# A change to a kernel

A Trainium2 kernel in raw Bass. Each change is traced through the code before it is run; then its result is given, and at the end why.

## The inputs

From the reference program:

~~~python
D_MODEL = 1024
BATCH = 1
SEQ = 512
DEPTH = 2
N_MIXERS = 3
BLOCK = 128
ROPE_THETA = 500000.0
ROPE_FRAC = 4
EPS = 1e-6
NEG_INF = -1e30
A_HEADS = 8
A_QK_DIM = 128
A_ROPE_DIM = A_QK_DIM // ROPE_FRAC
A_NOPE_DIM = A_QK_DIM - A_ROPE_DIM
A_V_DIM = 128
A_KV_RANK = 256
IDX_HEADS = 16
IDX_DIM = 64
TOPK_MAX = 256
B_HEADS = 16
B_KV_HEADS = 4
B_HEAD_DIM = 64
B_WINDOW = 128
C_HEADS = 8
C_HEAD_DIM = 128
C_BRANCHES = ((128, 1), (512, 4), (2048, 16))
MEM_LEN = 256
MEM_HEADS = 4
MEM_HEAD_DIM = 64
MEM_WIDTH = MEM_HEADS * MEM_HEAD_DIM
D_FF = 2816
CONV_WIDTH = 3
MIX_WIDTH = 1024
OUT_IN = MIX_WIDTH + MEM_WIDTH
A_SPLITS = (A_HEADS * A_QK_DIM, A_KV_RANK, A_ROPE_DIM, IDX_HEADS * IDX_DIM, IDX_DIM, IDX_HEADS, MEM_WIDTH)
B_SPLITS = (B_HEADS * B_HEAD_DIM, B_KV_HEADS * B_HEAD_DIM, B_KV_HEADS * B_HEAD_DIM, MEM_WIDTH)
C_SPLITS = (C_HEADS * C_HEAD_DIM, C_HEADS * C_HEAD_DIM, C_HEADS * C_HEAD_DIM, MEM_WIDTH)
N_A = len(range(0, DEPTH, N_MIXERS))
EXPAND = 2
def setup_inputs(seed=0):
    out = dict(first_inputs(seed))
    for name, value in second_inputs(seed + 1).items():
        if name != "x":
            out[name + "_2"] = value
    return out
def setup_inputs(seed=0):
    import zlib
    import numpy as np
    out = dict(_drawn_inputs(seed))
    spreads = {}
    factors = {'g_mem': 8.0,
     'a_kv_norm': 6.797,
     'b_sinks': 5.94,
     'f_conv_b': 2.875,
     'a_norm_2': 5.295,
     'kv_norm_2': 64.0,
     'cmp_pos_k_2': 58.858,
     'cmp_pos_v_2': 30.176,
     'b_norm_2': 64.0,
     'final_norm_2': 29.799,
     'g_ffn': 3.87}
    for name, (base, spread) in spreads.items():
        noise = np.random.default_rng([zlib.crc32(name.encode()), seed]).standard_normal(out[name].shape)
        drawn = base * np.exp(spread * noise) if base else spread * noise
        out[name] = __import__('jax').numpy.asarray(drawn.astype(out[name].dtype))
    for name, factor in factors.items():
        out[name] = (out[name] * factor).astype(out[name].dtype)
    return out
~~~

## The kernel

This version passes the check below. Parts that the changes do not touch are left out, as marked.

~~~python
import concourse.bass as bass
from concourse import mybir
from contextlib import ExitStack
P = 128
S = 512
D = 1024
DT = D // P
NB = S // P
CB = 8
CW = CB * P
MEM = 256
FT = 2816 // P
CT = 2048 // P
DOWN_CHUNKS = -(-FT // CB)
EPS = 1e-6
NEG = -1e30
TAKEN = -3e38
TOPK = 128
NCMP = 32
FPAD = 544
TWO_PI = 6.283185307179586
PI_HI = 6.28125
PI_LO = TWO_PI - PI_HI
ROUNDER = 12582912.0
STAGES = [("mem", 8), ("afront", 4), ("idx", 8), ("aq", 16), ("amem", 2), ("aout", 16), ("up0", 2 * FT),
# ... lines 26 to 28 left out
CH, NCHUNKS = {}, 0
# ... lines 30 to 32 left out
TILES = [("mem", 8), ("afront", 4), ("idx", 8), ("aq", 24), ("amem", 2), ("aout", 8), ("up0", 2 * FT), ("down0", 8),
# ... lines 34 to 39 left out
ROPES = [("krope", 1), ("kidx", 1), ("idx", 8), ("aq", 8), ("bk", 2), ("bq", 8), ("nk_s", 2), ("nk_w", 2),
# ... lines 41 to 45 left out
NORMS = [("mem", 8), ("amix", 8), ("ckv", 2), ("affn", 8), ("bmix", 8), ("bffn", 8), ("final1", 8), ("conv", 8),
         ("kv2", 8), ("q2", 8), ("final2", 8)]
NQ = {name: q for q, (name, _) in enumerate(NORMS)}
PLAIN = ("final1", "final2")
SBASE = [sum(k for n, k in NORMS[:q] if n not in PLAIN) for q in range(len(NORMS) + 1)]
RESIDUALS = {name: DT * k for k, name in enumerate(("aout", "down0", "bout", "down1", "cout", "nout"))}
NBASE = [sum(k for _, k in NORMS[:q]) for q in range(len(NORMS) + 1)]
TURNS = [("memv", 4), ("widx", 1), ("bv", 2), ("cmpv", 1), ("nv_s", 2), ("nv_w", 2), ("gates", 1)]
TN, _t = {}, 0
for _name, _count in TURNS:
    TN[_name] = _t
    _t += _count
class Attention:
    def __init__(self, name, tiles, units, branches, chunks, dv, scale, first_score, first_unit, first_tile, first_pass,
                 out0):
        self.name, self.tiles, self.chunks, self.dv, self.scale = name, tiles, chunks, dv, scale
        self.units = [(hh, b, branch) for branch in branches for hh, b in units]
        self.first_score, self.first_unit, self.first_tile, self.out0 = first_score, first_unit, first_tile, out0
        self.first_pass, self.passes, self.m, self.n = first_pass, len(branches), len(units), len(self.units)
        self.ahead = 3 if self.m == 8 else 2
        self.at_scale, self.at_turn, self.at_gate, self.at_hi, self.at_lo = (1, 2, 3, 4, 5) if self.m == 8 else (
            0, 1, 1, 2, 3)
        self.at_query = {"aq": 1, "nq": 9}.get(name, 2)
    def split(self, u):
        return u // self.m, u % self.m
    def region(self, u):
        hh, b, _ = self.units[u]
        return b * (P // self.dv) + hh
    def keys(self, j):
        _, b, branch = self.units[j]
        if branch == "mem":
            return 0, MEM
        if branch == "band":
            return (0, P) if b == 0 else ((b - 1) * P, 2 * P)
        if branch == "cmp":
            return 0, NCMP
        return 0, (b + 1) * P
IDX_UNITS = [(hh, b) for hh in range(2) for b in range(1, NB)]
IDX_SCORES = 8 * len(IDX_UNITS)
def _attentions():
    made, score, unit, tile, done = {}, IDX_SCORES, 0, 0, 0
    pair = [(hh, b) for hh in range(2) for b in range(NB)]
    for name, tiles, units, branches, chunks, dv, dim, out0 in (
            ("aq", 8, [(0, b) for b in range(NB)], ["topk"], 2, 128, 128, 0),
            ("amem", 2, pair, ["mem"], 1, 64, 64, 8), ("bq", 8, pair, ["band"], 1, 64, 64, 0),
            ("bmem", 2, pair, ["mem"], 1, 64, 64, 8), ("nq", 8, pair, ["cmp", "slc", "win"], 1, 64, 64, 0)):
        made[name] = Attention(name, tiles, units, branches, chunks, dv, float(dim) ** -0.5, score, unit, tile, done,
                               out0)
        n = tiles * len(units) * len(branches)
        score, unit, tile, done = score + n, unit + n, tile + tiles, done + tiles * len(branches)
    return made
ATT = _attentions()
VECS = [("g_mix", 16), ("g_ffn", 16), ("g_mem", 8), ("g_final", 8), ("a_norm", 8), ("kv_norm", 8), ("b_norm", 8),
        ("final_norm", 8), ("a_kv_norm", 2), ("f_conv_w", 2 * 3 * FT), ("f_conv_b", 2 * FT), ("a_conv_w", 3 * CT),
        ("sinks", 16), ("pos_k", 18), ("pos_v", 18)]
VC, NVEC = {}, 0
# ... lines 102 to 104 left out
CONSTS = [("ident", P), ("causal", S), ("band", 2 * P), ("cmp", NB * NCMP), ("half", 2), ("inv128", 1), ("sgn128", 1),
          ("inv64", 1), ("sgn64", 1), ("rowvalid", 1)]
CC, NCONST = {}, 0
# ... lines 108 to 110 left out
SHUF128 = [(i + 16) % 32 for i in range(32)]
SHUF64 = [(i + 8) % 16 if i < 16 else i for i in range(32)]
class At:
    def __init__(self, base, i=0, per=0):
        assert per % 2 == 0
        self.v = base + i * per if per else base
        self.par = base % 2
        self.half = base // 2 + i * (per // 2) if per else base // 2
        self.args = (base, i, per)
    def __add__(self, k):
        return At(self.args[0] + k, *self.args[1:])
class Links:
    def __init__(self, eng, sem):
        self.eng, self.sem, self.n, self.shift = eng, sem, 0, 0
    def mark(self, instruction):
        self.n += 1
        instruction.then_inc(self.sem, 1)
    def catch(self):
        self.eng.wait_ge(self.sem, self.shift + self.n)
    def __call__(self, instruction):
        self.mark(instruction)
        self.catch()
    def begin(self, i, per):
        self.shift, self.at = i * per, self.n
    def end(self, per, trips):
        assert self.n - self.at == per, (self.n - self.at, per)
        self.n, self.shift = self.at + per * trips, 0
def build(nc, wstream, xin, memin, posin, vecin, cstin, tab2in, out):
    f32, f32r, i32 = mybir.dt.float32, mybir.dt.float32r, mybir.dt.int32
    ALU, ACT = mybir.AluOpType, mybir.ActivationFunctionType
    ds = bass.ds
    place = [-(-nc.sbuf_base // 32) * 32]
    def put(name, cols, dt=f32, at=None):
        if at is None:
            at, place[0] = place[0], place[0] + -(-4 * cols // 32) * 32
            assert place[0] <= nc.sbuf_top, (name, place[0] - nc.sbuf_top)
        return nc.alloc_sbuf_tensor_at(name, [P, cols], dt, offset=at)
# ... lines 148 to 152 left out
    tab64 = put("tab64", 2 * S)
# ... lines 154 to 158 left out
    KB = 1024
# ... lines 160 to 165 left out
    o_sb, qraw, rtmp = put("o_sb", S, at=sc0 + 12 * KB), put("qraw", S, at=sc0 + 14 * KB), put("rtmp", S, at=sc0 + 16 * KB)
    qs, qn = put("qs", 2 * S, at=sc0 + 18 * KB), put("qn", 2 * S, at=sc0 + 22 * KB)
# ... lines 168 to 175 left out
    half = FT * S * 4
# ... lines 177 to 182 left out
    a_k, a_v = put("a_k", 2 * S, at=g0 + 20 * KB), put("a_v", 2 * S, at=g0 + 24 * KB)
    c_hi, c_lo = put("c_hi", 2 * S, f32r, at=g0 + 28 * KB), put("c_lo", 2 * S, f32r, at=g0 + 32 * KB)
    kidx, tab128 = put("kidx", 2 * S, at=g0 + 36 * KB), put("tab128", 2 * S, at=g0 + 40 * KB)
# ... lines 186 to 205 left out
    def V(name, k=0):
        return vec[:, VC[name] + k:VC[name] + k + 1]
    def VD(name, k):
        return vec[:, ds(k + VC[name], 1)]
    def C(name, k=0, n=1):
        return cst[:, CC[name] + k:CC[name] + k + n]
    def causal(b):
        return C("causal", (NB - 1 - b) * P, (b + 1) * P)
    def ST(k, par):
        return stats[:, 2 * k + par:2 * k + par + 1]
    MX, NEGM = range(2)
    def of_pass(tile, g, r, n=1):
        return tile[:, (g % 2) * 8 + r:(g % 2) * 8 + r + n]
    with ExitStack() as ctx:
        def sem(name):
            return ctx.enter_context(nc.semaphore(name))
        def bank(name):
            return ctx.enter_context(nc.psum_tensor(name, [P, 512], f32))
# ... lines 224 to 228 left out
        ld = {n: sem(f"loaded_{n}") for n in ("mem", "x", "vec", "cst", "pos", "tab2")}
# ... lines 230 to 247 left out
        roped = sem("roped")
# ... lines 249 to 262 left out
        def _(sp):
            sp.dma_start(memT[:, :], memin).then_inc(ld["mem"], 16)
            sp.dma_start(vec[:, :], vecin).then_inc(ld["vec"], 16)
            sp.dma_start(cst[:, :], cstin).then_inc(ld["cst"], 16)
# ... lines 267 to 277 left out
        NORM = {
# ... lines 279 to 284 left out
        SUMS = [ps[0], ps[1], pt[0], pt[1]]
        def settle(eng):
            eng.sem_inc(settled, 1)
        def sl(start, n):
            return slice(start, start + n) if isinstance(start, int) else ds(start, n)
        def attention_tiles(eng, ph, tile, links=None, per=0):
            tile(ph, 0, 0)
            trips = ph.tiles // 2 - 1
            if trips:
                with eng.Fori(0, trips) as i:
                    if links:
                        links.begin(i, per)
                    tile(ph, i, 1)
                    tile(ph, i, 2)
                if links:
                    links.end(per, trips)
            tile(ph, 0, ph.tiles - 1)
        def later(ph, i, j, u):
            if u < ph.n:
                return i, j, u
            if isinstance(i, int) and j == ph.tiles - 1:
                return None
            return i, j + 1, u - ph.n
        def before(ph, i, j, p):
            if p:
                return i, j, p - 1
            if isinstance(i, int) and j == 0:
                return None
            return i, j - 1, ph.passes - 1
        def unit_of(ph, i, j, u):
            return ph.first_unit + (i * 2 + j) * ph.n + u
        def pass_of(ph, i, j, p):
            return ph.first_pass + (i * 2 + j) * ph.passes + p
        def bank_of(ph, j, p):
            return (j * ph.passes + p) % 2
        def more(ph, i, j):
            return not (isinstance(i, int) and j == ph.tiles - 1)
        def next_chunk(ph, i, j, c):
            return At(CH[ph.name] + (j + 1) * ph.chunks + c, i, 2 * ph.chunks)
        def next_tile(ph, i, j, k):
            per = 3 if ph.name == "aq" else ph.chunks
            return At(TL[ph.name] + (j + 1) * per + k, i, 2 * per)
        @block.gpsimd
        def _(pool):
# ... lines 329 to 332 left out
            def inverse_root(name):
                q = NQ[name]
                pool.wait_ge(var_ready, q + 1)
                nc.gpsimd.tensor_tensor(r4[:, :], v4[:, :], mhalf[:, :], ALU.pow).then_inc(rs_ready, 1)
# ... lines 337 to 341 left out
            inverse_root("bmix")
            pool.wait_ge(roped, RP["nk_s"] + 1)
            pool.dma_start(tab64[:, :], tab2in).then_inc(ld["tab2"], 16)
            for name in ("bffn", "final1", "conv"):
                inverse_root(name)
# ... lines 347 to 357 left out
        def _(act):
            act.sem_inc(sq_used, 2)
            def split_hi(c):
                if isinstance(c.v, int) and c.v >= NCHUNKS:
                    return
                act.wait_ge(chunk_loaded[c.par], c.half * 16 + 16)
                act.wait_ge(chunk_used, c.v + 1)
                nc.scalar.activation(w_hi[:, c.par * CW:(c.par + 1) * CW], raw[:, c.par * CW:(c.par + 1) * CW],
                                     ACT.Copy).then_inc(hi_ready, 1)
            def take(dst, t, c, n=S, func=ACT.Copy, scale=1.0, rows=slice(0, P)):
                act.wait_ge(chunk_used, c.v + 3)
                nc.scalar.activation(dst, pj[t.par][rows, 0:n], func, scale=scale).then_inc(pj_free[t.par], 1)
            def norm(name, waits):
                src, n, _, _, hi, _ = NORM[name]
# ... lines 372 to 380 left out
                if hi is None:
                    return
                for m in range(k):
                    s = SBASE[q] + m
                    act.wait_ge(hf_ready, s + 1)
                    nc.scalar.activation(hi[:, m * n:(m + 1) * n], hf[:, (s % 2) * S:(s % 2) * S + n],
                                         ACT.Copy).then_inc(hhi_ready, 1)
            def after(name):
                return lambda m: (x_ready, RESIDUALS[name] + m + 1)
            def turn(t, c, number, dst, src, n=S, func=ACT.Copy, scale=1.0):
                take(vraw[:, 0:n], t, c, n)
                act.wait_ge(v_turned, number + 1)
                return nc.scalar.activation(dst, src, func, scale=scale)
            def bank3(number, lo, n):
                return pt[number % 2][:, :].rearrange("p (b c) -> p b c", b=NB)[:, :, lo:lo + n]
            def query(ph, i, j, first=False):
                c, t = next_chunk(ph, i, j, 0), next_tile(ph, i, j, 0)
                par = (j + 1) % 2
                split_hi(c + 2)
                if ph.units[0][2] == "mem":
                    take(qs[:, par * S:(par + 1) * S], t, c)
                else:
                    r = RP[ph.name] + 1 + j + i * 2
                    act.wait_ge(roped, r + 1)
                    dst = qn[:, par * S:(par + 1) * S] if ph.name == "nq" else qraw[:, :]
                    take(dst, t, c)
                if ph.name == "aq":
                    split_hi(c + 3)
                    take(a_k[0:96, par * S:(par + 1) * S], t + 1, c + 1, rows=slice(0, 96))
                    take(a_v[:, par * S:(par + 1) * S], t + 2, c + 1)
            def softmax(ph, i, j, u):
                at = later(ph, i, j, u)
                if at is None:
                    return
                i, j, u = at
                a = unit_of(ph, i, j, u)
                par = u % 2
                w = ph.keys(u)[1]
                p, _ = ph.split(u)
                g, r = bank_of(ph, j, p), ph.region(u)
                act.wait_ge(max_ready, a + 1)
                act.wait_ge(p_turned, a + 1)
                if ph.name == "bq":
                    h = (i * 2 + j) * 2 + ph.units[u][0]
                    settle(act)
                    nc.scalar.activation(of_pass(esink, g, r), nsink[:, sl(h, 1)], ACT.Exp, scale=-1.0,
                                         bias=ST(NEGM, par))
                nc.scalar.activation(p_sb[:, par * S:par * S + w], s_sb[:, par * S:par * S + w], ACT.Exp,
                                     scale=ph.scale, bias=ST(NEGM, par),
                                     accum_out=of_pass(lsum, g, r)).then_inc(exp_done, 1)
            def bring(ph, i, j, u):
                a = unit_of(ph, i, j, u)
                par = u % 2
                w = ph.keys(u)[1]
                act.wait_ge(p_turned, a + 3)
                act.wait_ge(pv_done, a + 1)
                rows = slice(0, min(w, P))
                n = max(w, P)
                nc.scalar.activation(pT[rows, par * S:par * S + n], pt[par][rows, 0:n],
                                     ACT.Copy).then_inc(pT_ready, 1)
            def output_hi(ph, i, j):
                t = i * 2 + j
                o = (ph.out0 + t) * S
                if ph.name == "nq":
                    act.wait_ge(y_ready, t + 1)
                    src = ysb
                else:
                    act.wait_ge(o_turned, ph.first_tile + t + 1)
                    src = po[bank_of(ph, j, ph.passes - 1)]
                settle(act)
                nc.scalar.activation(G_hi[:, sl(o, S)], src[:, :], ACT.Copy).then_inc(out_hi, 1)
            def tile(ph, i, j):
                for u in range(ph.n):
                    p, v = ph.split(u)
                    bring(ph, i, j, u)
                    if u == ph.at_query and more(ph, i, j):
                        query(ph, i, j)
                    softmax(ph, i, j, u + 2)
                    last = before(ph, i, j, p)
                    if v == ph.at_hi and p == 0 and last:
                        output_hi(ph, *last[:2])
            def attention(name):
                ph = ATT[name]
                query(ph, 0, -1)
                softmax(ph, 0, 0, 0)
                softmax(ph, 0, 0, 1)
                attention_tiles(act, ph, tile)
                output_hi(ph, 0, ph.tiles - 1)
            def splits(stage, per, trips):
                with act.Fori(0, trips) as i:
                    for k in range(per):
                        split_hi(At(CH[stage] + k + 2, i, per))
            def feed_forward(l):
                up, base = CH[f"up{l}"], TL[f"up{l}"]
                with act.Fori(0, FT) as i:
                    split_hi(At(up + 2, i, 2))
                    t = At(base, i, 2)
                    act.wait_ge(pj_free[t.par], t.half + 2)
                    nc.scalar.activation(fb[:, :], fa[:, :], ACT.Silu).then_inc(act_ready, 1)
                    split_hi(At(up + 3, i, 2))
                    t = At(base + 1, i, 2)
                    act.wait_ge(pj_free[t.par], t.half + 2)
                    settle(act)
                    nc.scalar.activation(G_hi[:, ds(i * S, S)], fc[:, :], ACT.Copy).then_inc(g_hi_ready, 1)
# ... lines 485 to 497 left out
            for k, tab in enumerate((tab64, tab128)):
                act.wait_ge(angle_ready, k + 1)
                nc.scalar.activation(tab[:, S:2 * S], ang[:, :], ACT.Sin)
                nc.scalar.activation(tab[:, 0:S], turns[:, :], ACT.Sin).then_inc(sin_ready, 1)
            norm("amix", lambda m: (ld["x"], 16))
            for k in range(4):
# ... lines 504 to 507 left out
                elif k == 2:
                    act.wait_ge(roped, RP["krope"] + 1)
                    take(qraw[:, :], t, c)
                    act.wait_ge(v_turned, TN["widx"] + 1)
                    nc.scalar.activation(widx[:, :].rearrange("p (b c) -> p b c", b=NB), bank3(TN["widx"], 0, 16),
                                         ACT.Copy, scale=1024.0 ** -0.5)
                else:
                    act.wait_ge(roped, RP["kidx"] + 1)
                    take(qraw[:, :], t, c)
            tk = TL["afront"]
            act.wait_ge(roped, RP["idx"] + 1)
            norm("ckv", lambda m: (pj_free[(tk + m) % 2], (tk + m) // 2 + 2))
            def idx_query(i, j):
                c, t = At(CH["idx"] + 1 + j, i, 2), At(TL["idx"] + 1 + j, i, 2)
                split_hi(c + 2)
                act.wait_ge(roped, RP["idx"] + 1 + j + i * 2 + 1)
                take(qraw[:, :], t, c)
            def idx_tile(i, j, more):
                t = i * 2 + j
                for u, (hh, b) in enumerate(IDX_UNITS):
                    s = t * len(IDX_UNITS) + u
                    w = (b + 1) * P
                    act.wait_ge(score_done, s + 1)
                    act.wait_ge(idx_added, s + 1)
                    nc.scalar.activation(s_sb[:, (u % 2) * S:(u % 2) * S + w], ps[u % 2][:, 0:w],
                                         ACT.Relu).then_inc(score_taken, 1)
                    if u == 1 and more:
                        idx_query(i, j)
# ... lines 536 to 547 left out
            for k in range(2):
                c, t = At(CH["bfront"] + k), At(TL["bfront"] + k)
                split_hi(c + 2)
                act.wait_ge(roped, RP["bk"] + k + 1)
                take(qraw[:, :], t, c)
            for k in range(2):
# ... lines 554 to 564 left out
            with act.Fori(0, CT) as i:
# ... lines 566 to 571 left out
                split_hi(c + 5)
                act.wait_ge(pj_free[(t + 3).par], (t + 3).half + 2)
                settle(act)
                nc.scalar.activation(G_hi[:, ds(i * S, S)], fg[:, :], ACT.Copy).then_inc(g_hi_ready, 1)
# ... lines 576 to 580 left out
            for k in range(4):
# ... lines 582 to 588 left out
                take(fraw[0:64, S:2 * S], t, c, rows=slice(64, P))
                act.wait_ge(pj_free[t.par], t.half + 2)
                low = f_hi[which][0:64, 2 * pair * FPAD:2 * (pair + 1) * FPAD].rearrange("p (g c) -> p g c", g=2)
                high = f_hi[which][64:P, 2 * pair * FPAD:2 * (pair + 1) * FPAD].rearrange("p (g c) -> p g c", g=2)
# ... lines 593 to 609 left out
            for s, (kn, vn, branch) in enumerate((("nk_s", "nv_s", "slc"), ("nk_w", "nv_w", "win"))):
                for k in range(2):
                    c, t = At(CH["nkv"] + 4 * s + k), At(TL["nkv"] + 4 * s + k)
                    split_hi(c + 2)
                    act.wait_ge(roped, RP[kn] + k + 1)
                    take(qraw[:, :], t, c)
                for k in range(2):
                    c, t = At(CH["nkv"] + 4 * s + 2 + k), At(TL["nkv"] + 4 * s + 2 + k)
                    split_hi(c + 2)
                    turn(t, c, TN[vn] + k,
                         n_v[branch][:, :].rearrange("p (b c) -> p b c", b=NB)[:, :, k * P:(k + 1) * P],
                         bank3(TN[vn] + k, 0, P))
            act.wait_ge(roped, RP["nq"] + 1)
            norm("q2", after("cout"))
            c, t = At(CH["gates"]), At(TL["gates"])
# ... lines 625 to 638 left out
        def _(dve):
# ... lines 640 to 648 left out
            dve.wait_ge(setup, 1)
            def split_lo(c):
                if isinstance(c.v, int) and c.v >= NCHUNKS:
                    return
                dve.wait_ge(hi_ready, c.v + 1)
                here = slice(c.par * CW, (c.par + 1) * CW)
                nc.vector.tensor_tensor(w_lo[:, here], raw[:, here], w_hi[:, here].bitcast(f32),
                                        ALU.subtract).then_inc(lo_ready, 1)
            def complete(c):
                dve.wait_ge(chunk_used, c.v + 3)
            def norm(name):
# ... lines 660 to 672 left out
                def low(m):
                    s = SBASE[q] + m
                    dve.wait_ge(hhi_ready, s + 1)
                    here = slice(m * n, (m + 1) * n)
                    nc.vector.tensor_tensor(lo[:, here], hf[:, (s % 2) * S:(s % 2) * S + n], hi[:, here].bitcast(f32),
                                            ALU.subtract).then_inc(h_ready, 1)
                for m in range(k):
                    here = slice(m * n, (m + 1) * n)
                    if hi is None:
                        nc.vector.scalar_tensor_tensor(out=src[:, here], in0=src[:, here], scalar=V(gain, first + m),
                                                       in1=px[:, 0:n], op0=ALU.mult, op1=ALU.mult).then_inc(h_ready, 1)
                        continue
                    s = SBASE[q] + m
                    if m >= 2:
                        dve.wait_ge(h_ready, NBASE[q] + m - 1)
                    nc.vector.scalar_tensor_tensor(out=hf[:, (s % 2) * S:(s % 2) * S + n], in0=src[:, here],
                                                   scalar=V(gain, first + m), in1=px[:, 0:n],
                                                   op0=ALU.mult, op1=ALU.mult).then_inc(hf_ready, 1)
                    if m:
                        low(m - 1)
                if hi is not None:
                    low(k - 1)
                dve.wait_ge(h_ready, NBASE[q + 1])
            def rope(dst, src, tab, mask, t):
                dve.wait_ge(pj_free[t.par], t.half + 2)
                nc.vector.tensor_tensor(dst, src, tab[:, 0:S], ALU.mult)
                link(nc.vector.stream_shuffle(rtmp[:, :], src, mask))
                link(nc.vector.tensor_tensor(rtmp[:, :], rtmp[:, :], tab[:, S:2 * S], ALU.mult))
                return nc.vector.tensor_tensor(dst, dst, rtmp[:, :], ALU.add)
            def spread_keys(dst, pair):
                for g in range(2):
                    for hh in range(2):
                        col = ((2 * pair + g) * 2 + hh) * S
                        last = nc.vector.tensor_copy(dst[hh * 64:hh * 64 + 64, col:col + S], ktmp[g * 64:g * 64 + 64, 0:S])
                return last
            def query(ph, i, j):
                c, t = next_chunk(ph, i, j, 0), next_tile(ph, i, j, 0)
                par = (j + 1) % 2
                split_lo(c + 2)
                if ph.units[0][2] != "mem":
                    src = qn[:, par * S:(par + 1) * S] if ph.name == "nq" else qraw[:, :]
                    tab, mask = (tab128, SHUF128) if ph.name == "aq" else (tab64, SHUF64)
                    rope(qs[:, par * S:(par + 1) * S], src, tab, mask, t).then_inc(roped, 1)
                if ph.name == "aq":
                    split_lo(c + 3)
            def bias(ph, u):
                _, b, branch = ph.units[u]
                if branch == "topk" and b:
                    return bias_a[:, (b - 1) * S:(b - 1) * S + (b + 1) * P]
                if branch == "mem":
                    return C("causal", 0, MEM)
                if branch == "band":
                    return C("band", P, P) if b == 0 else C("band", 0, 2 * P)
                if branch == "cmp":
                    return C("cmp", b * NCMP, NCMP)
                return causal(b)
            def maximum(ph, i, j, u):
                at = later(ph, i, j, u)
                if at is None:
                    return
                i, j, u = at
                s, a = ph.first_score + (i * 2 + j) * ph.n + u, unit_of(ph, i, j, u)
                par = u % 2
                w = ph.keys(u)[1]
                dve.wait_ge(score_done, s + 1)
                dve.wait_ge(exp_done, a + 1)
                settle(dve)
                nc.vector.tensor_tensor_reduce(out=s_sb[:, par * S:par * S + w], in0=ps[par][:, 0:w], in1=bias(ph, u),
                                               scale=1.0, scalar=-3.0e38, op0=ALU.add, op1=ALU.max,
                                               accum_out=ST(MX, par)).then_inc(score_taken, 1)
                dve.wait_ge(score_taken, s + 3)
                if ph.name == "bq":
                    h = (i * 2 + j) * 2 + ph.units[u][0]
                    nc.vector.tensor_scalar(ST(NEGM, par), ST(MX, par), -ph.scale, nsink[:, sl(h, 1)],
                                            ALU.mult, ALU.min).then_inc(max_ready, 1)
                else:
                    nc.vector.tensor_scalar(ST(NEGM, par), ST(MX, par), -ph.scale, None, ALU.mult).then_inc(max_ready, 1)
            def scale_pass(ph, i, j, p):
                t, g = i * 2 + j, bank_of(ph, j, p)
                end = unit_of(ph, i, j, (p + 1) * ph.m - 1)
                n = ph.m
                dve.wait_ge(exp_done, end + 3)
                total, c = of_pass(lsum, g, 0, n), of_pass(coef, g, 0, n)
                if ph.name == "bq":
                    link(nc.vector.tensor_tensor(c, total, of_pass(esink, g, 0, n), ALU.add))
                    total = c
                link(nc.vector.reciprocal(c, total))
                if ph.name == "nq":
                    gates = gate[:, :].rearrange("p (b c) -> p b c", b=NB)[:, :, sl(t * 2 + p * 16, 2)]
                    c3 = c.rearrange("p (b h) -> p b h", b=NB)
                    link(nc.vector.tensor_tensor(c3, c3, gates, ALU.mult))
                dve.wait_ge(pv_done, end + 3)
                if ph.first_tile or not (isinstance(i, int) and j == 0):
                    dve.wait_ge(o_turned, ph.first_tile + t)
                settle(dve)
                dst = o_sb if p == 0 else om
                scaled = nc.vector.tensor_tensor(dst[:, :].rearrange("p (r c) -> p r c", r=n),
                                                 po[g][:, :].rearrange("p (r c) -> p r c", r=n),
                                                 c.unsqueeze(2).broadcast_to([P, n, ph.dv]), ALU.mult)
                if p:
                    link(scaled)
                    scaled = nc.vector.tensor_tensor(o_sb[:, :], o_sb[:, :], om[:, :], ALU.add)
                scaled.then_inc(o_scaled, 1)
                dve.wait_ge(o_scaled, pass_of(ph, i, j, p) + 1)
            def gate_output(ph, i, j):
                t = i * 2 + j
                dve.wait_ge(o_turned, ph.first_tile + t + 1)
                dve.wait_ge(out_ready, ph.first_tile + t + 1)
                nc.vector.tensor_tensor(ysb[:, :], po[bank_of(ph, j, ph.passes - 1)][:, :], zsil[:, sl(t * S, S)],
                                        ALU.mult).then_inc(y_ready, 1)
            def output_lo(ph, i, j):
                t = i * 2 + j
                o = (ph.out0 + t) * S
                src = ysb if ph.name == "nq" else po[bank_of(ph, j, ph.passes - 1)]
                dve.wait_ge(out_hi, ph.first_tile + t + 1)
                nc.vector.tensor_tensor(G_lo[:, sl(o, S)], src[:, :], G_hi[:, sl(o, S)].bitcast(f32),
                                        ALU.subtract).then_inc(out_ready, 1)
            def tile(ph, i, j):
                for u in range(ph.n):
                    p, v = ph.split(u)
                    maximum(ph, i, j, u + 2)
                    last = before(ph, i, j, p)
                    if last and v == ph.at_scale:
                        scale_pass(ph, *last)
                    if u == ph.at_query and more(ph, i, j):
                        query(ph, i, j)
                    if last and p == 0:
                        if v == ph.at_gate and ph.name == "nq":
                            gate_output(ph, *last[:2])
                        if v == ph.at_lo:
                            output_lo(ph, *last[:2])
            LINKS = {"aq": 2 * (2 + 1), "amem": 0, "bq": 2 * (2 + 2), "bmem": 0, "nq": 2 * (2 + 8)}
            def attention(name):
                ph = ATT[name]
                query(ph, 0, -1)
                maximum(ph, 0, 0, 0)
                maximum(ph, 0, 0, 1)
                attention_tiles(dve, ph, tile, link, LINKS[name])
                end = ph.tiles - 1
                scale_pass(ph, 0, end, ph.passes - 1)
                if ph.name == "nq":
                    gate_output(ph, 0, end)
                output_lo(ph, 0, end)
            def residual(stage, per):
                def two(i, last=False):
                    for j in range(2):
                        for k in range(per):
                            split_lo(At(CH[stage] + j * per + k + 2, i, 2 * per))
                        c, t = At(CH[stage] + (j + 1) * per - 1, i, 2 * per), At(TL[stage] + j, i, 2)
                        complete(c)
                        here = xT[:, sl((i * 2 + j) * S, S)]
                        nc.vector.tensor_tensor(here, here, pj[t.par][:, :], ALU.add).then_inc(pj_free[t.par], 1)
                        dve.wait_ge(pj_free[t.par], t.half + 2)
                        dve.sem_inc(x_ready, 1)
                trips = DT // 2 - (1 if stage == "nout" else 0)
# ... lines 828 to 892 left out
            for k in range(4):
                c, t = At(CH["afront"] + k), At(TL["afront"] + k)
                split_lo(c + 2)
                if k == 2:
                    link(rope(ktmp[:, 0:S], qraw[:, :], tab128, SHUF128, t))
                    for par in range(2):
                        last = nc.vector.tensor_copy(a_k[96:P, par * S:(par + 1) * S], ktmp[96:P, 0:S])
                    last.then_inc(roped, 1)
                if k == 3:
                    link(rope(ktmp[:, S:2 * S], qraw[:, :], tab64, SHUF64, t))
                    for hh in range(2):
                        last = nc.vector.tensor_scalar(kidx[:, hh * S:(hh + 1) * S], ktmp[:, S:2 * S], C("half", hh), None,
                                                       ALU.mult)
                    last.then_inc(roped, 1)
            norm("ckv")
            def idx_query(i, j):
                c, t = At(CH["idx"] + 1 + j, i, 2), At(TL["idx"] + 1 + j, i, 2)
                par = (j + 1) % 2
                split_lo(c + 2)
                rope(qs[:, par * S:(par + 1) * S], qraw[:, :], tab64, SHUF64, t).then_inc(roped, 1)
            def idx_tile(i, j, more):
                t = i * 2 + j
                for u, (hh, b) in enumerate(IDX_UNITS):
# ... lines 916 to 959 left out
            for k in range(4):
                c, t = At(CH["bfront"] + k), At(TL["bfront"] + k)
                split_lo(c + 2)
                if k < 2:
                    link(rope(ktmp[:, 0:S], qraw[:, :], tab64, SHUF64, t))
                    spread_keys(b_k, k).then_inc(roped, 1)
            attention("bq")
            attention("bmem")
# ... lines 968 to 972 left out
            with dve.Fori(0, CT) as i:
# ... lines 974 to 976 left out
                split_lo(c + 3)
                dve.wait_ge(pj_free[t.par], t.half + 2)
                complete(c + 1)
                nc.vector.tensor_tensor(fb[:, :], fa[:, :], pj[(t + 1).par][:, :],
                                        ALU.mult).then_inc(pj_free[(t + 1).par], 1)
                dve.wait_ge(pj_free[(t + 1).par], (t + 1).half + 2)
                w = [VD("a_conv_w", i + j * CT) for j in range(3)]
                link(nc.vector.tensor_scalar(fc[:, :], fb[:, :], w[2], None, ALU.mult))
# ... lines 985 to 988 left out
                split_lo(c + 4)
                dve.wait_ge(pj_free[t.par], t.half + 1 + 2)
                link(nc.vector.tensor_tensor(fe[:, :], fc[:, :], fd[:, :], ALU.mult))
                split_lo(c + 5)
# ... lines 993 to 1021 left out
            for k in range(4):
# ... lines 1023 to 1027 left out
                nc.vector.tensor_scalar(hidx[:, :], pj[t.par][:, 0:P], hb[:, 0:1], None, ALU.add).then_inc(pj_free[t.par], 1)
                dve.wait_ge(pj_free[t.par], t.half + 2)
                link(nc.vector.tensor_tensor(hidt[:, :], hidx[:, :], hidx[:, :], ALU.mult))
                link(nc.vector.tensor_scalar(hidt[:, :], hidt[:, :], 0.044715, 1.0, ALU.mult, ALU.add))
# ... lines 1032 to 1048 left out
            for s, (kn, branch) in enumerate((("nk_s", "slc"), ("nk_w", "win"))):
                for k in range(4):
                    c, t = At(CH["nkv"] + 4 * s + k), At(TL["nkv"] + 4 * s + k)
                    split_lo(c + 2)
                    if k < 2:
                        link(rope(ktmp[:, 0:S], qraw[:, :], tab64, SHUF64, t))
                        spread_keys(n_k[branch], k).then_inc(roped, 1)
            norm("q2")
            split_lo(At(CH["gates"] + 2))
# ... lines 1058 to 1067 left out
        def _(pe):
# ... lines 1069 to 1075 left out
            def product(acc, w0, cpar, x, first, last):
                col = cpar * CW + w0 * P
                passes = ((w_hi, 0), (w_hi, 1), (w_lo, 0))
                for k, (w, part) in enumerate(passes):
                    mm = nc.tensor.matmul(acc, w[:, col:col + P], x[part], start=first and k == 0, stop=last and k == 2)
                return mm
            def arrived(c):
                pe.wait_ge(lo_ready, c.v + 3)
            def free(t):
                pe.wait_ge(pj_free[t.par], t.half + 1)
            def project(c, t, hi, lo, n=S, norm=None, some=range(CB)):
                if 0 in some:
                    arrived(c)
                    free(t)
                for k in some:
                    if norm:
                        pe.wait_ge(h_ready, NBASE[NQ[norm]] + k + 1)
                    mm = product(pj[t.par][:, 0:n], k, c.par, (hi[:, k * n:(k + 1) * n], lo[:, k * n:(k + 1) * n]),
                                 k == 0, k == CB - 1)
                if CB - 1 in some:
                    mm.then_inc(chunk_used, 1)
            def norm(name):
# ... lines 1098 to 1111 left out
                mm.then_inc(factor_ready, 1)
            def turn(t, number, src=None, width=P, blocks=NB):
                pe.wait_ge(pj_free[t.par], t.half + 2)
                src = vraw if src is None else src
                for b in range(blocks):
                    mm = nc.tensor.transpose(pt[number % 2][0:width, b * P:(b + 1) * P], src[:, b * width:(b + 1) * width],
                                             ident)
                mm.then_inc(v_turned, 1)
            def query(ph, i, j, normed=None, some=range(CB)):
                c, t = next_chunk(ph, i, j, 0), next_tile(ph, i, j, 0)
                project(c, t, h_hi, h_lo, norm=normed, some=some)
            def keys_values(ph, i, j):
                c, t = next_chunk(ph, i, j, 0), next_tile(ph, i, j, 0)
                if ph.name == "aq":
                    arrived(c + 1)
                    free(t + 1)
                    for k in range(2):
                        product(pj[(t + 1).par][:, :], k, (c + 1).par,
                                (c_hi[:, k * S:(k + 1) * S], c_lo[:, k * S:(k + 1) * S]), k == 0, k == 1)
                    free(t + 2)
                    acc = pj[(t + 2).par]
                    for b in range(NB):
                        for k in range(2):
                            col = (c + 1).par * CW + (2 + k) * P
                            here = slice(k * S + b * P, k * S + (b + 1) * P)
                            for n, (x, w) in enumerate(((c_hi, w_hi), (c_hi, w_lo), (c_lo, w_hi))):
                                mm = nc.tensor.matmul(acc[:, b * P:(b + 1) * P], x[:, here], w[:, col:col + P],
                                                      start=k == 0 and n == 0, stop=k == 1 and n == 2)
                    mm.then_inc(chunk_used, 1)
            def score_(ph, i, j, u):
# ... lines 1142 to 1148 left out
                if u == 0:
                    if branch in ("mem", "topk"):
                        per = 3 if branch == "topk" else 1
                        q = At(TL[ph.name] + j * per + per - 1, i, 2 * per)
                        pe.wait_ge(pj_free[q.par], q.half + 2)
                    if branch != "mem":
                        pe.wait_ge(roped, RP[ph.name] + t + 2)
                q = qn if branch == "cmp" else qs
                if branch == "topk":
# ... lines 1158 to 1222 left out
            def turn_output(ph, i, j):
                pe.wait_ge(o_scaled, pass_of(ph, i, j, ph.passes - 1) + 1)
                out_bank = po[bank_of(ph, j, ph.passes - 1)]
                for b in range(NB):
                    mm = nc.tensor.transpose(out_bank[:, b * P:(b + 1) * P], o_sb[:, b * P:(b + 1) * P], ident)
                mm.then_inc(o_turned, 1)
# ... lines 1229 to 1248 left out
            def attention(name, normed=None):
                ph = ATT[name]
                query(ph, 0, -1, normed)
                keys_values(ph, 0, -1)
                for u in range(ph.ahead):
                    score_(ph, 0, 0, u)
                turn_p(ph, 0, 0, 0)
                attention_tiles(pe, ph, tile)
                turn_output(ph, 0, ph.tiles - 1)
            def down(stage, per, kt, trips=DT // 2):
                def two(i):
                    for j in range(2):
                        t = At(TL[stage] + j, i, 2)
                        free(t)
                        for n in range(per):
                            c = At(CH[stage] + j * per + n, i, 2 * per)
                            arrived(c)
                            for k in range(n * CB, min(kt, (n + 1) * CB)):
                                here = slice(k * S, (k + 1) * S)
                                mm = product(pj[t.par][:, :], k % CB, c.par, (G_hi[:, here], G_lo[:, here]),
                                             k == 0, k == kt - 1)
                            mm.then_inc(chunk_used, 1)
                with pe.Fori(0, trips) as i:
                    two(i)
            def feed_forward(l):
                up, base = CH[f"up{l}"], TL[f"up{l}"]
                pe.wait_ge(h_ready, NBASE[NQ["affn" if l == 0 else "bffn"] + 1])
                with pe.Fori(0, FT) as i:
                    for k in range(2):
                        project(At(up + k, i, 2), At(base + k, i, 2), h_hi, h_lo)
                pe.wait_ge(g_ready, (l + 1) * FT + 1)
                down(f"down{l}", DOWN_CHUNKS, FT)
# ... lines 1281 to 1295 left out
            def idx_query(i, j):
                project(At(CH["idx"] + 1 + j, i, 2), At(TL["idx"] + 1 + j, i, 2), h_hi, h_lo)
            def idx_tile(i, j, more):
                t = i * 2 + j
                pe.wait_ge(roped, RP["idx"] + t + 2)
                for u, (hh, b) in enumerate(IDX_UNITS):
                    w = (b + 1) * P
                    pe.wait_ge(score_taken, t * len(IDX_UNITS) + u + 1)
                    nc.tensor.matmul(ps[u % 2][:, 0:w], qs[:, j * S + b * P:j * S + (b + 1) * P],
                                     kidx[:, hh * S:hh * S + w], start=True, stop=True).then_inc(score_done, 1)
                    if u == 1 and more:
                        idx_query(i, j)
# ... lines 1308 to 1344 left out
            for k in range(4):
# ... lines 1346 to 1349 left out
                if k:
                    earlier = At(TL["cmp"] + k - 1)
                    pe.wait_ge(pj_free[earlier.par], earlier.half + 2)
                for n in range(2):
                    c = At(CH["cmp"] + 2 * k + n)
# ... lines 1355 to 1386 left out
            attention("nq")
            pe.wait_ge(out_ready, ATT["nq"].first_tile + 8 + 1)
            down("nout", 1, DT)
            norm("final2")
def kernel(**inputs):
# ... lines 1392 to 1396 left out
    def cols(w, k, c0, n=P):
        b = np.zeros((P, P), f)
        b[:, 0:n] = w[k * P:(k + 1) * P, c0:c0 + n]
        return b
    def picked(w, k, index):
        return w[k * P:(k + 1) * P][:, index]
    zero = np.zeros((P, P), f)
    chunks = []
    def chunk(blocks):
        chunks.append(np.stack(list(blocks) + [zero] * (CB - len(blocks)), axis=1))
    def plain(w, c0, count, kt=CB):
        for m in range(count):
            blocks = [cols(w, k, c0 + m * P) for k in range(kt)]
            for n in range(0, kt, CB):
                chunk(blocks[n:n + CB])
# ... lines 1412 to 1432 left out
    def feed_forward(l):
        for m in range(FT):
            plain(a["f_w_up"][l], m * P, 1)
            plain(a["f_w_up"][l], FT * P + m * P, 1)
        plain(a["f_w_down"][l], 0, DT, FT)
# ... lines 1438 to 1461 left out
    def tiles(v):
        return np.ascontiguousarray(v.reshape(-1, P).T)
    def positions(e):
        return np.concatenate([tiles(e.reshape(-1)), np.zeros((P, 2), f)], 1)
# ... lines 1466 to 1477 left out
    def rotation(dim, at):
        rot = dim // 4
        freq = (np.float64(500000.0) ** (-np.arange(0, rot, 2) / rot)).astype(f)
        inv, sgn = np.zeros(P, f), np.zeros(P, f)
        for h in range(0, P, dim):
            inv[h + at:h + at + rot] = np.concatenate([freq, freq])
            sgn[h + at:h + at + rot] = np.concatenate([-np.ones(rot // 2), np.ones(rot // 2)])
        return inv[:, None], sgn[:, None]
# ... lines 1486 to 1492 left out
    def feature_major(x, n):
        return np.ascontiguousarray(x.T.reshape(DT, P, n).transpose(1, 0, 2).reshape(P, DT * n))
# ... lines 1495 to 1499 left out
    args = [nc.dram_tensor(f"in_{n}", v.shape, mybir.dt.from_np(v.dtype), kind="ExternalInput").ap()
            for n, v in arrays.items()]
    args.append(nc.dram_tensor("out_x", (P, DT * S), mybir.dt.float32, kind="ExternalOutput").ap())
# ... lines 1503 to 1506 left out
~~~

## The check

Each version is built for the chip and then run in the instruction-level simulator with its race detector on. The run must end, and the outputs must be finite and agree with the reference within bounds. A version can fail by a data race, a semaphore race, a deadlock, NaN or inf, wrong values, a read of memory that it has not written, or a refusal by the build. The simulator fills memory that was never written with NaN and refuses most reads of bytes that still belong to an earlier tile.

## Change 1, to the kernel above

~~~diff
--- before.py
+++ after.py
@@ -65,7 +65,8 @@
         self.ahead = 3 if self.m == 8 else 2
         self.at_scale, self.at_turn, self.at_gate, self.at_hi, self.at_lo = (1, 2, 3, 4, 5) if self.m == 8 else (
             0, 1, 1, 2, 3)
-        self.at_query = {"aq": 1, "nq": 9}.get(name, 2)
+        self.at_query = {"aq": 1, "nq": 10}.get(name, 2)
+        self.at_refill = {"aq": 2, "nq": 13}.get(name, 6)
     def split(self, u):
         return u // self.m, u % self.m
     def region(self, u):
@@ -396,7 +397,6 @@
             def query(ph, i, j, first=False):
                 c, t = next_chunk(ph, i, j, 0), next_tile(ph, i, j, 0)
                 par = (j + 1) % 2
-                split_hi(c + 2)
                 if ph.units[0][2] == "mem":
                     take(qs[:, par * S:(par + 1) * S], t, c)
                 else:
@@ -404,10 +404,13 @@
                     act.wait_ge(roped, r + 1)
                     dst = qn[:, par * S:(par + 1) * S] if ph.name == "nq" else qraw[:, :]
                     take(dst, t, c)
-                if ph.name == "aq":
-                    split_hi(c + 3)
-                    take(a_k[0:96, par * S:(par + 1) * S], t + 1, c + 1, rows=slice(0, 96))
-                    take(a_v[:, par * S:(par + 1) * S], t + 2, c + 1)
+            def keys_values(ph, i, j):
+                c, t = next_chunk(ph, i, j, 0), next_tile(ph, i, j, 0)
+                par = (j + 1) % 2
+                take(a_k[0:96, par * S:(par + 1) * S], t + 1, c + 1, rows=slice(0, 96))
+                take(a_v[:, par * S:(par + 1) * S], t + 2, c + 1)
+            def refill(ph, i, j, k=0):
+                split_hi(next_chunk(ph, i, j, k) + 2)
             def softmax(ph, i, j, u):
                 at = later(ph, i, j, u)
                 if at is None:
@@ -453,8 +456,15 @@
                 for u in range(ph.n):
                     p, v = ph.split(u)
                     bring(ph, i, j, u)
-                    if u == ph.at_query and more(ph, i, j):
-                        query(ph, i, j)
+                    if more(ph, i, j):
+                        if u == ph.at_query:
+                            query(ph, i, j)
+                        if u == ph.at_refill:
+                            refill(ph, i, j)
+                        if u == 2 and ph.name == "aq":
+                            keys_values(ph, i, j)
+                        if u == 3 and ph.name == "aq":
+                            refill(ph, i, j, 1)
                     softmax(ph, i, j, u + 2)
                     last = before(ph, i, j, p)
                     if v == ph.at_hi and p == 0 and last:
@@ -462,6 +472,10 @@
             def attention(name):
                 ph = ATT[name]
                 query(ph, 0, -1)
+                refill(ph, 0, -1)
+                if name == "aq":
+                    keys_values(ph, 0, -1)
+                    refill(ph, 0, -1, 1)
                 softmax(ph, 0, 0, 0)
                 softmax(ph, 0, 0, 1)
                 attention_tiles(act, ph, tile)
@@ -694,9 +708,13 @@
                     low(k - 1)
                 dve.wait_ge(h_ready, NBASE[q + 1])
             def rope(dst, src, tab, mask, t):
+                rope_start(dst, src, tab, mask, t)
+                return rope_end(dst, tab)
+            def rope_start(dst, src, tab, mask, t):
                 dve.wait_ge(pj_free[t.par], t.half + 2)
                 nc.vector.tensor_tensor(dst, src, tab[:, 0:S], ALU.mult)
                 link(nc.vector.stream_shuffle(rtmp[:, :], src, mask))
+            def rope_end(dst, tab):
                 link(nc.vector.tensor_tensor(rtmp[:, :], rtmp[:, :], tab[:, S:2 * S], ALU.mult))
                 return nc.vector.tensor_tensor(dst, dst, rtmp[:, :], ALU.add)
             def spread_keys(dst, pair):
@@ -705,16 +723,20 @@
                         col = ((2 * pair + g) * 2 + hh) * S
                         last = nc.vector.tensor_copy(dst[hh * 64:hh * 64 + 64, col:col + S], ktmp[g * 64:g * 64 + 64, 0:S])
                 return last
-            def query(ph, i, j):
-                c, t = next_chunk(ph, i, j, 0), next_tile(ph, i, j, 0)
+            def query(ph, i, j, half):
+                t = next_tile(ph, i, j, 0)
                 par = (j + 1) % 2
-                split_lo(c + 2)
-                if ph.units[0][2] != "mem":
-                    src = qn[:, par * S:(par + 1) * S] if ph.name == "nq" else qraw[:, :]
-                    tab, mask = (tab128, SHUF128) if ph.name == "aq" else (tab64, SHUF64)
-                    rope(qs[:, par * S:(par + 1) * S], src, tab, mask, t).then_inc(roped, 1)
-                if ph.name == "aq":
-                    split_lo(c + 3)
+                if ph.units[0][2] == "mem":
+                    return
+                dst = qs[:, par * S:(par + 1) * S]
+                src = qn[:, par * S:(par + 1) * S] if ph.name == "nq" else qraw[:, :]
+                tab, mask = (tab128, SHUF128) if ph.name == "aq" else (tab64, SHUF64)
+                if half == 0:
+                    rope_start(dst, src, tab, mask, t)
+                else:
+                    rope_end(dst, tab).then_inc(roped, 1)
+            def refill(ph, i, j, k=0):
+                split_lo(next_chunk(ph, i, j, k) + 2)
             def bias(ph, u):
                 _, b, branch = ph.units[u]
                 if branch == "topk" and b:
@@ -794,8 +816,15 @@
                     last = before(ph, i, j, p)
                     if last and v == ph.at_scale:
                         scale_pass(ph, *last)
-                    if u == ph.at_query and more(ph, i, j):
-                        query(ph, i, j)
+                    if more(ph, i, j):
+                        if u == ph.at_query:
+                            query(ph, i, j, 0)
+                        if u == ph.at_query + 1:
+                            query(ph, i, j, 1)
+                        if u == ph.at_refill:
+                            refill(ph, i, j)
+                        if u == 3 and ph.name == "aq":
+                            refill(ph, i, j, 1)
                     if last and p == 0:
                         if v == ph.at_gate and ph.name == "nq":
                             gate_output(ph, *last[:2])
@@ -804,7 +833,11 @@
             LINKS = {"aq": 2 * (2 + 1), "amem": 0, "bq": 2 * (2 + 2), "bmem": 0, "nq": 2 * (2 + 8)}
             def attention(name):
                 ph = ATT[name]
-                query(ph, 0, -1)
+                query(ph, 0, -1, 0)
+                query(ph, 0, -1, 1)
+                refill(ph, 0, -1)
+                if name == "aq":
+                    refill(ph, 0, -1, 1)
                 maximum(ph, 0, 0, 0)
                 maximum(ph, 0, 0, 1)
                 attention_tiles(dve, ph, tile, link, LINKS[name])
~~~

### Trace

1. Hunks in order.
   - `Attention.__init__`: `at_query` for "nq" goes from 9 to 10. A new `at_refill` is 2 for aq, 13 for nq and 6 otherwise.
   - ACT `query`: loses both `split_hi` calls and the `a_k`/`a_v` takes. These become `refill` (`w_hi`, `hi_ready`, `chunk_used`) and `keys_values` (`a_k`, `a_v`, `pj_free`).
   - ACT `tile`: query at `at_query`, refill at `at_refill`. For aq, keys_values runs at u=2 and the second refill at u=3.
   - ACT `attention`: the prologue calls the same pieces in sequence.
   - DVE `rope`: split into `rope_start` (`dst`, `rtmp`, one link) and `rope_end` (`rtmp`, `dst`, one link).
   - DVE `query`: takes `half`; `roped` is incremented only in half 1. `split_lo` moves to `refill`.
   - DVE `tile`: half 0 at `at_query`, half 1 at `at_query + 1`, plus refills.
   - DVE `attention`: the prologue runs half 0, half 1, then the refills.

2. Chunk order. Do `hi_ready` and `lo_ready` still count chunks in order? ACT in aq does `refill` k=0 at u=2 (chunk c+2) and k=1 at u=3 (chunk c+3). DVE does the same at u=2 and u=3. Each tile that has a successor makes two calls, ascending, and the prologue two more. `split_hi(C)` waits `chunk_used >= C+1`, while `take` of chunk c waits `c+3`, so c+2 needs exactly chunk c finished. The order and the overwrite guard of `w_hi` both hold. For bq, the mem phases and nq there is one call per tile at u=6 or u=13, inside n (8, 8, 24).

3. Link counts. `LINKS["aq"] = 2*(2+1)`: each tile makes one link in `rope_start`, one in `rope_end` and one reciprocal, which is 3, and a Fori trip of two tiles makes 6. For bq it is 2+2 per tile. For nq, half 0 at u=10 and half 1 at u=11 lie in one tile, so it is 2 plus (2+3+3)=8. `Links.end` is satisfied.

4. Does anything overwrite `rtmp` or the half-made `dst` between the halves? For nq the halves are at u=10 and u=11, that is p=1, v=2 and v=3. `scale_pass` runs at v=1, so at u=9 and u=17, and only `maximum(13)` falls between. For bq the halves are at u=2 and u=3, and `scale_pass` is at u=1. For aq they are at u=1 and u=2, and `scale_pass` is at u=0. `maximum` writes `s_sb` and `stats`; `rtmp` is at sc0+16 KiB, and the placement of `s_sb` is in lines left out. `rope_start` ends in a link wait on the shuffle, and `rope_end` waits on its multiply before the add. The skill's VectorE page says that a semaphore removes the stale read in a same-engine read after write; the link on the shuffle covers `rtmp`, and the same link sequence still stands between the write of `dst` and the add.

5. `qraw` and `qn` reuse. ACT waits `roped >= r+1` before the take, and `roped` now comes after the second half. `qraw` is read only in half 0, so this is stricter than needed.

6. Does moving half 1 delay `roped` beyond something DVE itself waits for? In DVE's `tile`, each u starts with `maximum(ph, i, j, u + 2)`, and only later comes `if u == ph.at_query + 1: query(ph, i, j, 1)`. For aq, `units` has four entries, one pass and `topk`, so n=4, and `at_query + 1` is 2.
   - Tile 0, u=0: `maximum(2)`.
   - u=1: `maximum(3)`, then half 0 for tile 1, with no increment of `roped`.
   - u=2: `maximum(4)`. `later` finds 4 ≥ n and, as j=0 is not 7, returns tile 1, unit 0. There `s = 48 + 1*4 + 0 = 52` (IDX_SCORES is 8*6=48), so DVE waits `score_done >= 53`. Half 1 comes after this wait in the same stream.

7. Who produces score 53? PE's `score_` at u==0 has `if branch != "mem": pe.wait_ge(roped, RP[ph.name] + t + 2)`. The branch is `topk`, so it applies. ROPES gives krope 1, kidx 1, idx 8, so RP["aq"] is 10. For tile 1 the threshold is 10+1+2 = 13.
   - Value available: ACT's krope wait is `RP["krope"] + 1` = 1 with no rope done, and PE's idx wait for t=0 is 2+0+2 = 4 after three ropes. Both fit a starting value of 1.
   - Ropes completed by then: krope, kidx, eight idx, and aq tile 0 in the prologue, which is 11. `roped` stands at 12.
   - The thirteenth count is `rope_end(...).then_inc(roped, 1)` for tile 1, behind DVE's wait of step 6.

   PE therefore waits for `roped` 13, DVE waits for `score_done` 53, and neither moves. The body of `score_` is partly left out, but this wait is printed and stands before that unit's matmul. In the old code the whole rope ran at u=1, ahead of `maximum(4)`, which kept the cycle open.

8. Could another engine break the cycle? Only DVE increments `roped` by ropes in the printed lines. DVE handles its stream in order and the wait blocks the later half. The `score_done` increment for unit 52 can come only from PE's matmul for it. Nothing depends on timing.

9. Same test on the other phases. In bq n=8, so `maximum` first reaches the next tile at u=6, while half 1 is at u=3. In nq n=24, so it is u=22 against half 1 at u=11. In the mem phases `query` returns at once and PE's score does not wait on `roped`. Only aq crosses over.

10. ACT's later take of `a_v` at u=2 also comes under PE's u==0 wait, `pe.wait_ge(pj_free[q.par], q.half + 2)` with the third tile of the group. ACT gets there after `bring(2)`, which needs the transpose of unit 2, and `softmax(3)` before it needs score 3. PE's `tile` is left out. With `ahead` 2 and one turn in the prologue, those plausibly precede the next tile's score, so this is not the cause. ACT's `softmax(4)` then stays waiting on `max_ready`, behind DVE.

11. Weighing. Steps 2 to 5 and 9 close on counts and positions. Steps 6 and 7 leave a certain circular wait in the first aq tile, before any output is written, on every schedule. No race or uninitialised read was found ahead of it. The forecast is a hang in the aq attention between DVE (`score_done`) and PE (`roped`), with ACT stalled after them.

Verdict before the run: it deadlocks (chance of passing: 3 in 100).

### Result

The version deadlocked.

~~~text
DeadlockException: Deadlock detected!
simulate(): machine quiescent with 8 timeline(s) still parked — deadlock:
  Core 0: DVE waits for PE, PE waits for DVE.
  The program has branches, so an instruction said to be still to come may never run.
  Core 0: DVE is stuck at I-3636 (EventSemaphore, just before kernel.py:762): score_done (Sem124) is 52 and must be >= 53. PE I-7581 (Matmult, kernel.py:1202) would add 1, but comes 1 instruction after I-7580, where PE is stuck; 171 more instructions would add to it.
  Core 0: PE is stuck at I-7580 (EventSemaphore, just before kernel.py:1202): roped (Sem137) is 12 and must be >= 13. DVE I-3642 (TensorTensor, kernel.py:719) would add 1, but comes 5 instructions after I-3636, where DVE is stuck; 16 more instructions would add to it.
  Core 0: SP is stuck at I-12744 (FusedRegOps, just before kernel.py:274): lo_ready (Sem109) is 26 and must be >= 27. DVE I-3644 (TensorTensor, kernel.py:669) would add 1, but comes 6 instructions after I-3636, where DVE is stuck; 79 more instructions would add to it.
  Core 0: PL is stuck at I-185 (TensorTensor, kernel.py:337): var_ready (Sem117) is 3 and must be >= 4. DVE I-4067 (TensorScalarPtr, kernel.py:680) would add 1, but comes 229 instructions after I-3636, where DVE is stuck; 7 more instructions would add to it.
  Core 0: ACT is stuck at I-581 (EventSemaphore, just before kernel.py:431): max_ready (Sem127) is 4 and must be >= 5. DVE I-3639 (TensorScalarPtr, kernel.py:771) would add 1, but comes 3 instructions aft
~~~

## Trying a fix

Steps 6 and 7 found it: DVE parks on score_done 52 of 53 while PE needs roped 13, holding 12. A repair must supply aq's increment before `maximum(4)`; running half 1 at u=1 does so, leaving PE, ACT and the longer phases unchanged.

~~~diff
--- before.py
+++ after.py
@@ -820,5 +820,5 @@
                         if u == ph.at_query:
                             query(ph, i, j, 0)
-                        if u == ph.at_query + 1:
+                        if u == ph.at_query + (0 if ph.name == "aq" else 1):
                             query(ph, i, j, 1)
                         if u == ph.at_refill:
~~~

For aq both halves follow `maximum(3)` at u=1, so `roped` reaches 13 before DVE waits for score 53. The aq link total stays 6 per trip, and bq and nq keep their split. The message shows PE past its `pj_free` wait for the later `a_v` take. The remaining risk is a hidden fault in nq, whose query moved to u=10 while PE's tile is left out; that seems small. Chance of passing: 88 in 100.

The patched version passed the check.

The pass confirms that moving aq's second half removes the cycle, and that the new nq positions hold, which the forecast had left open. It cures the fault and adds no wait. It gives up the spacing between the rope halves in aq alone; bq and nq keep theirs. No printed place needs the same mend. The refill and `keys_values` moves passed only together, so none is proven alone, and the patched version was not run on a chip.

## Why change 1 failed

The rule comes from the code: an in-order stream must not wait on a result that needs an increment later in that same stream. Before the change the whole aq rope ran at u=1, ahead of the look-ahead call that reaches into the next tile. A chip would hang too (not run); the skill's debugging page names unsatisfiable semaphore waits as a usual cause.

The trace in hindsight. The forecast was right, and by the real cause; steps 6 and 7 decided it.

Step 4 is incomplete on nq: `scale_pass` also runs at u=1 when there is an earlier tile, which is outside the two halves too.

The message bears out the starting value of 1 that step 7 inferred for `roped`, since no printed line sets it, and the printed wait in the partly hidden `score_`. ACT's place in `softmax(4)` matches its wait for the fifth `max_ready`.

Step 10 rested on a guess ("plausibly precede") about PE's left-out `tile`. ACT's stall at `max_ready` shows that it got past that take. Step 4 left the placement of `s_sb` open; neither run shows that placement, but the patched version passed with `maximum` still between the halves in nq and bq. The trace named no second fault, and the patched version showed none.

To carry over. When an increment is moved later in an engine's stream, run the look-ahead calls with the shortest tile: check that no wait now standing before the increment needs work that another engine starts only after it.
